# A change to a kernel

A Trainium2 kernel in raw Bass. Each change is traced through the code before it is run; then its result is given, and at the end why.

## The inputs

From the reference program:

~~~python
D_MODEL = 1024
BATCH = 1
SEQ = 512
DEPTH = 1
N_META = 16
D_SSD = D_MODEL
D_CONF = D_MODEL
D_MIX = D_SSD + D_CONF
SSD_HEADDIM = 64
SSD_HEADS = D_SSD // SSD_HEADDIM
SSD_GROUPS = 4
SSD_HPG = SSD_HEADS // SSD_GROUPS
SSD_STATE = 128
SSD_CONV = 4
SSD_CHUNK = 128
D_XBC = D_SSD + 2 * SSD_GROUPS * SSD_STATE
CONF_KERNEL = 31
D_IN = D_SSD + D_XBC + SSD_HEADS + 2 * D_CONF
PEER_HEADS = 8
PEER_NKEYS = 128
PEER_EXPERTS = PEER_NKEYS * PEER_NKEYS
PEER_DKEY = 256
PEER_TOPK = 16
PEER_BLOCK = 256
EPS = 1e-5
HEAD_DIM = 64
N_Q_HEADS = 8
N_KV_HEADS = 2
Q_REP = N_Q_HEADS // N_KV_HEADS
ATTN_WIDTH = N_Q_HEADS * HEAD_DIM
KV_WIDTH = N_KV_HEADS * HEAD_DIM
WINDOW = 128
ATTN_BLOCK = 128
N_GMLP_GROUPS = 8
GMLP_WIDTH = D_MODEL - ATTN_WIDTH
GMLP_GROUP_DIM = GMLP_WIDTH // N_GMLP_GROUPS
CHUNK = 128
MIX_WIDTH = ATTN_WIDTH + GMLP_WIDTH
IN_WIDTH = ATTN_WIDTH + 2 * KV_WIDTH + 2 * GMLP_WIDTH
N_EXPERTS = 32
TOP_K = 4
D_FF = D_MODEL
SWIGLU_LIMIT = 7.0
SWIGLU_ALPHA = 1.702
def setup_inputs(seed=0):
    out = dict(first_inputs(seed))
    for name, value in second_inputs(seed + 1).items():
        if name != "x":
            out[name + "_2"] = value
    return out
def setup_inputs(seed=0):
    import zlib
    import numpy as np
    out = dict(_drawn_inputs(seed))
    spreads = {}
    factors = {'ssd_conv_b': 2.778,
     'ssd_D': 10.657,
     'conf_conv_b': 3.146,
     'conf_ln_g': 2.779,
     'conf_ln_b': 5.152,
     'b_in_2': 3.62,
     'sinks_2': 49.815,
     'ln_v_g_2': 6.527,
     'ln_v_b_2': 24.121,
     'b_spatial_2': 4.153,
     'b_router_2': 4.347,
     'b_gate_2': 8.0,
     'b_up_2': 8.0,
     'b_down_2': 6.364,
     'ln2_b_2': 2.852,
     'ssd_norm_w': 2.751,
     'norm_ffn_w': 2.884,
     'b_out_2': 2.699}
    for name, (base, spread) in spreads.items():
        noise = np.random.default_rng([zlib.crc32(name.encode()), seed]).standard_normal(out[name].shape)
        drawn = base * np.exp(spread * noise) if base else spread * noise
        out[name] = __import__('jax').numpy.asarray(drawn.astype(out[name].dtype))
    for name, factor in factors.items():
        out[name] = (out[name] * factor).astype(out[name].dtype)
    return out
~~~

## The kernel

This version passes the check below. Parts that the changes do not touch are left out, as marked.

~~~python
from contextlib import ExitStack
import concourse.bass as bass
from concourse import mybir
F32 = mybir.dt.float32
F32R = mybir.dt.float32r
I32 = mybir.dt.int32
U32 = mybir.dt.uint32
BF16 = mybir.dt.bfloat16
ACT = mybir.ActivationFunctionType
ALU = mybir.AluOpType
AX = mybir.AxisListType
P = 128
# ... lines 13 to 15 left out
M = T // P
# ... lines 17 to 28 left out
PH = 8
# ... lines 30 to 63 left out
def stage_constants(nc, c):
    with Stage(nc, "const") as s:
        made = s.sem("made")
        with s.block() as block:
            @block.gpsimd
            def _(pool):
                pool.memset(c.ident[:], 0.0).then_inc(made, 1)
                pool.memset(c.ones[:], 1.0).then_inc(made, 1)
                pool.wait_ge(made, 2)
                pool.affine_select(out=c.ident[:], in_=c.ident[:], compare_op=ALU.not_equal, fill=1.0, base=0,
# ... lines 74 to 83 left out
def stage_norm_in(nc, c, a):
    with Stage(nc, "norm") as s:
        x = s.sb("x", [P, M + 1, D])
        junk = s.sb("junk", [P, D])
        wn = s.sb("wn", [P, KD])
        ss = s.sb("ss", [P, M + 1])
        root = s.sb("root", [P, M + 1])
# ... lines 91 to 95 left out
        squared, meaned, rooted, inverted, scaled = (s.sem(n) for n in ("squared", "meaned", "rooted", "inverted", "scaled"))
# ... lines 97 to 101 left out
        with s.block() as block:
# ... lines 103 to 112 left out
            def _(act):
                act.activation(warm[:], c.ones[:, 0:1], ACT.Sqrt)
                def squares(j, m):
                    n = P if m < M else META
                    act.wait_ge(loaded[m], 16)
                    act.activation(junk[0:n, :], x[0:n, m, :], ACT.Square,
                                   accum_out=ss[0:n, m:m + 1]).then_inc(squared, 1)
                def scale(j, m):
                    n = P if m < M else META
                    act.wait_ge(meaned, j + 1)
                    act.activation(root[0:n, m:m + 1], ss[0:n, m:m + 1], ACT.Sqrt).then_inc(rooted, 1)
                    act.wait_ge(inverted, j + 1)
                    act.activation(x[0:n, m, :], x[0:n, m, :], ACT.Copy, scale=root[0:n, m:m + 1]).then_inc(scaled, 1)
# ... lines 126 to 137 left out
            def _(dve):
                def root_of(j, m):
                    n = P if m < M else META
                    v, w = ss[0:n, m:m + 1], root[0:n, m:m + 1]
                    dve.wait_ge(squared, j + 1)
# ... lines 143 to 164 left out
            def _(pe):
                i = 0
                for j, m in enumerate((M, *range(M))):
                    n = P if m < M else META
                    pe.wait_ge(scaled, 1 + j)
                    for h in range(2):
                        if i >= 4:
                            pe.wait_ge(copied, i - 3)
                        for k in range(4):
                            t = pe.transpose(tp[:, i % 4, k, 0:n], x[0:n, m, (4 * h + k) * P:(4 * h + k + 1) * P],
                                             c.ident[0:n, 0:n])
                        t.then_inc(turned, 1)
                        i += 1
def stage_project(nc, c, a):
# ... lines 179 to 194 left out
    with Stage(nc, "proj") as s:
# ... lines 196 to 224 left out
        sig, a_out, g_ready, conv_end, tapped, chain = (s.sem(n) for n in ("sig", "a_out", "g_ready", "conv_end", "tapped", "chain"))
# ... lines 226 to 240 left out
        with s.block() as block:
# ... lines 242 to 263 left out
            def _(pe):
# ... lines 265 to 274 left out
                def turn_dt():
                    flat = dtT[:].rearrange("e h n -> e (h n)")
                    pe.wait_ge(*released(DT_TURN - 3))
                    for m in range(M + 1):
                        n, at = (META, 0) if m == 0 else (P, META + (m - 1) * P)
                        t = pe.transpose(ps[0:n, 7, 16 * m:16 * m + 16], flat[:, at:at + n], c.ident[0:HEADS, 0:HEADS])
# ... lines 281 to 372 left out
            def _(dve):
                step = chained(dve, chain)
# ... lines 375 to 468 left out
def stage_ssd(nc, c, a):
    CH = M + 1
    with Stage(nc, "ssd") as s:
# ... lines 472 to 496 left out
        aneg, dta_ok, cs_done, cs_ok, w_exp, chain, dve_w = (
            s.sem(n) for n in ("aneg", "dta_ok", "cs_done", "cs_ok", "w_exp", "chain", "dve_w"))
# ... lines 499 to 502 left out
        squared, sums, var, root, inv, spread, normed = (
            s.sem(n) for n in ("squared", "sums", "var", "root", "inv", "spread", "normed"))
# ... lines 505 to 512 left out
        with s.block() as block:
# ... lines 514 to 543 left out
            def _(pe):
# ... lines 545 to 554 left out
                def turn(ch):
# ... lines 556 to 558 left out
                    for h in range(2):
                        for k in range(4):
                            t = pe.transpose(X[0:n, h, k * P:(k + 1) * P], c.xbcT[:, 4 * h + k, at:at + n], c.ident[:])
# ... lines 562 to 584 left out
                def square_sums(n):
                    pe.wait_ge(squared, n + 1)
# ... lines 587 to 589 left out
                def turn_b(ch):
                    at, n = cols(ch)
                    pe.wait_ge(xdt_ok, ch + 1)
                    for g in range(GROUPS):
                        t = pe.transpose(X[0:n, 0, g * P:(g + 1) * P], c.xbcT[:, XT + g, at:at + n], c.ident[:])
# ... lines 595 to 599 left out
                def conf_spread():
                    pe.wait_ge(c_inv, 1)
                    for m in range(M):
                        mm = pe.matmul(tot[:, m * P:m * P + P], crstd[:, m:m + 1].to_broadcast([P, P]), c.ident[:],
# ... lines 604 to 649 left out
                for g in range(GROUPS):
                    for m in range(M):
                        n = GROUPS * m + g
                        mm = pe.matmul(wide[g][:, m * P:m * P + P], rstd[:, n:n + 1].to_broadcast([P, P]), c.ident[:],
# ... lines 654 to 656 left out
            def _(act):
# ... lines 658 to 667 left out
                def square(n):
# ... lines 669 to 673 left out
                    act.activation(sq[:, n % 4, :, :], c.yT[:, 2 * g:2 * g + 2, at:at + P], ACT.Square).then_inc(squared, 1)
# ... lines 675 to 703 left out
                act.wait_ge(var, 1)
                act.activation(rstd[:], rstd[:], ACT.Sqrt).then_inc(root, 1)
# ... lines 706 to 710 left out
            def _(dve):
                step = chained(dve, chain)
# ... lines 713 to 805 left out
                dve.tensor_scalar(rstd[:], y_sums, 1.0 / 256, EPS, ALU.mult, ALU.add).then_inc(var, 1)
                dve.wait_ge(root, 1)
# ... lines 808 to 815 left out
def stage_out_proj(nc, c, a):
    KT, RAW, RING = 2 * KD, 8, 6
    w_dram = rows(a["w_out"][0])
    with Stage(nc, "out1") as s:
# ... lines 820 to 827 left out
        (res_in, used, done, y_high, w_high, y_low, w_low, evicted, squared, meaned, rooted, inverted) = (
            s.sem(n) for n in ("res_in", "used", "done", "y_high", "w_high", "y_low", "w_low", "evicted", "squared",
# ... lines 830 to 832 left out
        with s.block() as block:
# ... lines 834 to 847 left out
            def _(act):
# ... lines 849 to 859 left out
                for m in range(M - 1):
                    v = c.rms[:, m:m + 1]
                    act.wait_ge(evicted, m + 1)
                    act.activation(w[:, m, :], c.h[:, m, :], ACT.Square, accum_out=v).then_inc(squared, 1)
# ... lines 864 to 900 left out
            def _(dve):
# ... lines 902 to 914 left out
                def root(m):
                    v = c.rms[:, m:m + 1]
                    dve.wait_ge(squared, m + 1)
# ... lines 918 to 920 left out
                for m in range(M):
                    evict(m)
                    if m >= 1:
                        root(m - 1)
def stage_token_norm(nc, c, a, name, dst, dstT=None, centre=False, norm=True, row_w=None, row_b=None, col_w=None,
                     save=None, first=None):
    src = c.h
    with Stage(nc, name) as s:
        junk = s.sb("junk", [P, 2, D])
# ... lines 930 to 936 left out
        (w_in, summed, meaned, centred, squared, var, root, inv, scaled, turned, copied, saved, chain) = (
            s.sem(n) for n in ("w_in", "summed", "meaned", "centred", "squared", "var", "root", "inv", "scaled",
                               "turned", "copied", "saved", "chain"))
        n_w = 16 * sum(v is not None for v in (row_w, row_b, col_w))
        with s.block() as block:
            @block.sync
            def _(sp):
# ... lines 944 to 951 left out
                if save is not None:
                    for m in range(M):
                        sp.wait_ge(scaled, m + 1)
                        sp.dma_start(tokens(save)[:, m, :], dst[:, m, :]).then_inc(saved, 16)
                    sp.wait_ge(saved, 16 * M)
            @block.scalar
            def _(act):
                if not norm:
                    return
                if centre:
                    for m in range(M):
                        act.activation(junk[:, m % 2, :], src[:, m, :], ACT.Copy, accum_out=stat[:, 0, m:m + 1]).then_inc(summed, 1)
                        act.wait_ge(summed, m + 1)
                for m in range(M):
                    if centre:
                        act.wait_ge(centred, m + 1)
                    act.activation(junk[:, m % 2, :], dst[:, m, :] if centre else src[:, m, :], ACT.Square,
                                   accum_out=stat[:, 1, m:m + 1]).then_inc(squared, 1)
                    act.wait_ge(squared, m + 1)
                act.wait_ge(var, 1)
                act.activation(stat[:, 1, :], stat[:, 1, :], ACT.Sqrt).then_inc(root, 1)
            @block.vector
            def _(dve):
                step = chained(dve, chain)
                if norm:
                    if centre:
                        dve.wait_ge(summed, M)
                        step(dve.tensor_scalar(stat[:, 0, :], stat[:, 0, :], 1.0 / D, None, ALU.mult))
                        for m in range(M):
                            dve.tensor_scalar(dst[:, m, :], src[:, m, :], stat[:, 0, m:m + 1], None,
                                              ALU.subtract).then_inc(centred, 1)
                    dve.wait_ge(squared, M)
                    dve.tensor_scalar(stat[:, 1, :], stat[:, 1, :], 1.0 / D, EPS, ALU.mult, ALU.add).then_inc(var, 1)
                    dve.wait_ge(root, 1)
# ... lines 986 to 988 left out
                for m in range(M if norm else 0):
                    x = (dst if centre else src)[:, m, :]
# ... lines 991 to 1016 left out
            def _(pe):
                if dstT is None:
                    return
                for i in range(2 * M):
# ... lines 1021 to 1025 left out
                    for k in range(4):
                        t = pe.transpose(tp[:, i % 4, k, :], dst[:, m, (4 * h + k) * P:(4 * h + k + 1) * P], c.ident[:])
# ... lines 1028 to 1037 left out
def stage_retrieve(nc, c, a):
# ... lines 1039 to 1051 left out
    with Stage(nc, "score") as s:
# ... lines 1053 to 1072 left out
        total = s.sb("total", [P, PH])
# ... lines 1074 to 1082 left out
        squared, meaned, rooted = (s.sem(n) for n in ("squared", "meaned", "rooted"))
        (keys_in, s_done, s_taken, s_used, chain, centred, exped, picks, turned, copied) = (
            s.sem(n) for n in ("keys_in", "s_done", "s_taken", "s_used", "chain", "centred",
# ... lines 1086 to 1096 left out
        with s.block() as block:
            @block.sync
            def _(sp):
# ... lines 1100 to 1108 left out
                saved = 0
                for i in range(R, TILES):
                    sp.wait_ge(w_l, i - R + 1)
                    load(i)
                    if saved < GROUPS_OF and early_index(G * saved + G - 1) + R + 1 <= i:
                        save(saved)
                        saved += 1
                for g in range(saved, GROUPS_OF):
# ... lines 1117 to 1128 left out
            def _(pe):
                def turn(m):
                    pe.wait_ge(normed, m + 1)
                    for h in range(2):
# ... lines 1133 to 1135 left out
                        for k in range(4):
                            t = pe.transpose(s_ps[:, i % 4, k, :], normal(m)[:, (4 * h + k) * P:(4 * h + k + 1) * P], c.ident[:])
# ... lines 1138 to 1189 left out
                for i in range(TILES):
# ... lines 1191 to 1194 left out
                    if i == turn_at:
                        pe.wait_ge(picks, UNITS)
                        pe.wait_ge(s_taken, 4 * UNITS)
                        for m in range(1, M):
                            for j in range(3):
                                t = pe.transpose(s_ps[:, m, j, :], pick[:, j, m, :], c.ident[:])
                            t.then_inc(turned, 1)
            @block.scalar
            def _(act):
# ... lines 1204 to 1209 left out
                def take(u):
                    if u >= 2:
                        act.wait_ge(s_used, u - 1)
                    for m in range(4):
                        act.wait_ge(s_done, 4 * u + m + 1)
                        act.activation(S[:, u % 2, m, :, :], s_ps[:, m, :, :], ACT.Copy).then_inc(s_taken, 1)
# ... lines 1216 to 1228 left out
                act.activation(xn[:, M - 2, :], c.h[:, M - 1, :], ACT.Square, accum_out=ms).then_inc(squared, 1)
# ... lines 1230 to 1238 left out
                for i in range(TILES):
                    evict(i)
                    if i in scored_at:
                        take(scored_at[i])
                    if i in exp_at:
                        u = exp_at[i]
                        act.wait_ge(centred, u + 1)
# ... lines 1246 to 1253 left out
            def _(dve):
                step = chained(dve, chain)
# ... lines 1256 to 1265 left out
                dve.wait_ge(squared, 1)
# ... lines 1267 to 1295 left out
                def share(u):
                    g = gate[:, u % 2, :, :]
                    dve.wait_ge(exped, u + 1)
                    step(dve.tensor_reduce(total[:], g, AX.X, ALU.add))
                    step(dve.reciprocal(total[:], total[:]))
                    out = pick[:, 2, :, 2 * TOPK * u:2 * TOPK * (u + 1)].rearrange("p m (k h) -> p m h k", h=2)
                    dve.tensor_tensor(out, g.rearrange("p (m h) k -> p m h k", m=M),
                                      total[:].rearrange("p (m h) -> p m h", m=M).unsqueeze(3).to_broadcast([P, M, 2, TOPK]),
                                      ALU.mult).then_inc(picks, 1)
                for u in range(UNITS):
# ... lines 1306 to 1320 left out
                    dve.tensor_tensor(gate[:, u % 2, :, :], best[:], best[:, :, 0:1].to_broadcast([P, PH, TOPK]),
                                      ALU.subtract).then_inc(centred, 1)
# ... lines 1323 to 1351 left out
def stage_gate_matrix(nc, c, a):
# ... lines 1353 to 1359 left out
    with Stage(nc, "gates") as s:
# ... lines 1361 to 1367 left out
        saved = [s.sem(f"saved{b}") for b in range(2)]
# ... lines 1369 to 1394 left out
        with s.block() as block:
# ... lines 1396 to 1462 left out
            def _(act):
                def early(t):
# ... lines 1465 to 1467 left out
                    if t == LOOPED:
                        act.wait_ge(saved[0], 16 * (BATCHES // 2))
# ... lines 1470 to 1486 left out
                def take(b, g):
                    n = R * per * b + g
                    act.wait_ge(g_done, n + (R + 1))
                    act.activation(out[:, b % 2, :, g * U:g * U + U],
                                   ps[:, g % R, :, :].rearrange("p t i -> p i t"), ACT.Copy).then_inc(taken, 1)
                    if n + R + 1 < ALL:
                        distance(n + R + 1)
                    if n + R < ALL:
                        tent(n + R)
# ... lines 1496 to 1503 left out
                for b in range(BATCHES):
                    if b >= 2:
                        act.wait_ge(saved[b % 2], 16 * (b // 2))
                    for g in range(per * R):
                        take(b, g)
# ... lines 1509 to 1522 left out
            def _(sp):
# ... lines 1524 to 1540 left out
                for b in range(BATCHES):
# ... lines 1542 to 1546 left out
                    if b == BATCHES - 1:
                        sp.wait_ge(saved[0], 16 * (BATCHES // 2))
# ... lines 1549 to 1553 left out
                    sp.dma_start(c.gates[b], out[:, b % 2, :, :].rearrange("p i t -> p (i t)")).then_inc(saved[b % 2], 16)
                for t in range(LOOPED, KEPT):
                    save(t)
                for b in range(2):
                    sp.wait_ge(saved[b], 16 * (BATCHES // 2))
# ... lines 1559 to 1561 left out
def stage_peer_experts(nc, c, a):
# ... lines 1563 to 1566 left out
    with Stage(nc, "experts") as s:
# ... lines 1568 to 1584 left out
        (wd_h, wd_l, wu_h, wu_l, hid_h, hid_l, new_h, new_l, h_done, gelued, gated, weighed, y_done, slotted, dotted,
         pair_bent, parted, added, paced, summed, squared) = (s.sem(n) for n in (
             "wd_h", "wd_l", "wu_h", "wu_l", "hid_h", "hid_l", "new_h", "new_l", "h_done", "gelued", "gated", "weighed",
             "y_done", "slotted", "dotted", "pair_bent", "parted", "added", "paced", "summed", "squared"))
        with s.block() as block:
# ... lines 1590 to 1624 left out
            def _(pool):
                pool.sem_inc(added, 4)
                def gather(it, r, u, e):
                    n, v = 2 * u + e, (2 * u + e) % 4
                    pool.wait_ge(added, it * 2 + (e + 1))
# ... lines 1630 to 1688 left out
            def _(act):
# ... lines 1690 to 1740 left out
                for m in range(M):
                    if m == 0:
                        act.wait_ge(added, 2 * STEPS + 4)
                    else:
                        act.wait_ge(summed, m)
                    act.activation(pair[:, m, 0:D], c.h[:, m, :], ACT.Square, accum_out=c.fin[:, m:m + 1]).then_inc(squared, 1)
            @block.vector
            def _(dve):
# ... lines 1749 to 1771 left out
                def project(nth, u, e):
# ... lines 1773 to 1775 left out
                    dve.scalar_tensor_tensor(out=d, in0=d, scalar=1.0, in1=c.x_first[:], op0=ALU.mult, op1=ALU.mult,
                                             accum_out=dot[:, u % 2, e:e + 1]).then_inc(dotted, 1)
# ... lines 1778 to 1780 left out
                def add(n, u, e):
                    if e == 0:
                        dve.wait_ge(parted, n)
                    dve.wait_ge(added, 2 * n + e + 2)
                    out = c.h[:, 0, :]
                    dve.scalar_tensor_tensor(out=out, in0=pair[:, (2 * u + e) % 4, D:2 * D], scalar=part[:, u % 2, e:e + 1],
                                             in1=out, op0=ALU.mult, op1=ALU.add).then_inc(added, 1)
# ... lines 1788 to 1830 left out
                for m in range(1, M):
                    out = c.h[:, m, :]
                    dve.tensor_tensor(out, out, Y[:, 2 * m - 2:2 * m, :].rearrange("p y n -> p (y n)"), ALU.add).then_inc(summed, 1)
# ... lines 1834 to 1839 left out
EXPERTS = 32
# ... lines 1841 to 1847 left out
def stage_project2(nc, c, a):
    WIDE, RAWS, RING = 256, 4, 2
    ORDER = ("gate", "gate", "kv", "q", "q", "u", "u")
    with Stage(nc, "proj2") as s:
# ... lines 1852 to 1867 left out
        (cb_in, rb_in, x_high, x_low, w_high, w_low, v_done, g_done, c_done, taken, added, gelued, chain, root,
         var) = (s.sem(n) for n in ("cb_in", "rb_in", "x_high", "x_low", "w_high", "w_low", "v_done", "g_done",
                                    "c_done", "taken", "added", "gelued", "chain", "root", "var"))
# ... lines 1871 to 1878 left out
        with s.block() as block:
# ... lines 1880 to 1892 left out
            def _(pe):
# ... lines 1894 to 1906 left out
                def turn(m):
                    pe.wait_ge(scaled, m + 1)
                    for h in range(2):
# ... lines 1910 to 1912 left out
                        for k in range(4):
                            mm = pe.transpose(tp(i)[:, k, :], c.h[:, m, (4 * h + k) * P:(4 * h + k + 1) * P], c.ident[:])
# ... lines 1915 to 1918 left out
                for n, kind in enumerate(ORDER):
# ... lines 1920 to 1935 left out
                    if n == 3:
                        pe.wait_ge(taken, 2)
                        for m in range(M):
                            mm = pe.transpose(ps[:, 4, m * P:m * P + P], vT[:, m * P:m * P + P], c.ident[:])
                        mm.then_inc(v_done, 1)
            @block.scalar
            def _(act):
# ... lines 1943 to 1950 left out
                def take(i):
                    out, t = chans[i]
                    act.wait_ge(c_done, i + 1)
                    act.activation(out, ps[:, 5 + i % 3, :], ACT.Identity if i < 6 else ACT.Gelu_apprx_tanh,
                                   bias=cb[:, t:t + 1]).then_inc(taken, 1)
# ... lines 1956 to 1969 left out
                for m in range(M):
                    act.wait_ge(added, m + 1)
                    act.activation(c.gtok[:, m, :], c.gtok[:, m, :], ACT.Gelu_apprx_tanh).then_inc(gelued, 1)
                act.wait_ge(cb_in, 16)
                take(0)
                take(1)
                split(4)
                take(2)
                act.wait_ge(var, 1)
                act.activation(stat[:, 1, :, :], stat[:, 1, :, :], ACT.Sqrt).then_inc(root, 1)
                take(3)
                split(5)
                take(4)
                take(5)
                split(6)
                for i in range(6, 10):
                    take(i)
            @block.vector
            def _(dve):
                step = chained(dve, chain)
# ... lines 1990 to 2019 left out
                for m in range(M):
                    dve.wait_ge(g_done, M + m + 1)
                    dve.tensor_tensor(c.gtok[:, m, :], ps[:, m, :], rb[:, P:P + 512], ALU.add).then_inc(added, 1)
# ... lines 2023 to 2025 left out
                mean, var_ = (stat[:, i, :, :].rearrange("p m g -> p (m g)") for i in range(2))
                dve.wait_ge(gelued, M)
                low(4)
                step(dve.tensor_reduce(mean, g3, AX.X, ALU.add))
                step(dve.tensor_scalar(mean, mean, 1.0 / 64, None, ALU.mult))
                step(dve.tensor_tensor(g3, g3, mean.unsqueeze(2).to_broadcast([P, M * GG, 64]), ALU.subtract))
                step(dve.tensor_tensor(sq3, g3, g3, ALU.mult))
                step(dve.tensor_reduce(var_, sq3, AX.X, ALU.add))
                dve.tensor_scalar(var_, var_, 1.0 / 64, EPS, ALU.mult, ALU.add).then_inc(var, 1)
                low(5)
                dve.wait_ge(root, 1)
# ... lines 2037 to 2042 left out
                dve.tensor_copy(c.vtok[:], ps[:, 4, :].rearrange("p (m d) -> p m d", m=M)).then_inc(added, 1)
def stage_attention(nc, c, a):
# ... lines 2045 to 2047 left out
    with Stage(nc, "attn") as s:
# ... lines 2049 to 2060 left out
        (masked, sink_in, ws_in, bs_in, s_done, maxed, exped, probs, chain, turned, pt_ok, o_done, o_taken, s_read,
         g_done, g_taken, ws_ok, bb_in, pre_ok) = (s.sem(n) for n in (
             "masked", "sink_in", "ws_in", "bs_in", "s_done", "maxed", "exped", "probs", "chain", "turned", "pt_ok",
# ... lines 2064 to 2068 left out
        with s.block() as block:
# ... lines 2070 to 2096 left out
            def _(pe):
# ... lines 2098 to 2107 left out
                def turn(i):
                    n, _ = unit(i)
                    pe.wait_ge(probs, i + 1)
                    for j in range(2):
                        if i >= 1:
                            pe.wait_ge(pt_ok, 2 * i - 1 + j)
                        for t in range(2):
                            for b in range(2):
                                if n > 0 or b == 1:
                                    x = pe.transpose(X[:, j, 2 * t + b, :], sc[:, i % DEEP, 2 * t + j, b * P:b * P + P], c.ident[:])
# ... lines 2118 to 2151 left out
            def _(act):
                def exps(i):
# ... lines 2154 to 2156 left out
                    for r in range(4):
                        act.activation(sc[:, b, r, lo:lo + width], sc[:, b, r, lo:lo + width], ACT.Exp,
                                       bias=top[:, b, 0, r:r + 1], accum_out=top[:, b, 2, r:r + 1])
# ... lines 2160 to 2182 left out
            def _(dve):
                step = chained(dve, chain)
# ... lines 2185 to 2234 left out
CHUNK = 512
RAW = 4
AHEAD = 3
def chunk_view(w, q):
    return w.rearrange("p (k n) -> p k n", n=CHUNK if q < 4 else D)
# ... lines 2240 to 2243 left out
def stage_mix_route(nc, c, a):
# ... lines 2245 to 2247 left out
    with Stage(nc, "route") as s:
# ... lines 2249 to 2256 left out
        mean = s.sb("mean", [P, M])
# ... lines 2258 to 2295 left out
        (gain_in, wr_in, br_in, bd_in, bias_in, cleared, made, used, done, y_high, w_high, y_low, w_low,
         bias_high, bd_high, chain, summed, centred, squared, var, root, scaled, saved) = (s.sem(n) for n in (
             "gain_in", "wr_in", "br_in", "bd_in", "bias_in", "cleared", "made", "used", "done",
             "y_high", "w_high", "y_low", "w_low", "bias_high", "bd_high", "chain", "summed", "centred", "squared", "var", "root",
             "scaled", "saved"))
        (turned, copied_a, copied_v, l_done, l_copied, flipped, shifted, exped, mem_ok, ranked, hot_ok, table_ok,
         own_ok, own_turned, slots_ok, slot_ok, ge_ok, ge_turned, ge_high) = (s.sem(n) for n in (
             "turned", "copied_a", "copied_v", "l_done", "l_copied", "flipped", "shifted", "exped", "mem_ok", "ranked",
             "hot_ok", "table_ok", "own_ok", "own_turned", "slots_ok", "slot_ok", "ge_ok", "ge_turned", "ge_high"))
# ... lines 2305 to 2315 left out
        ranks, total = acc[:, 0, 0, 0:M * EXPERTS], acc[:, 0, 0, M * EXPERTS:(M + 1) * EXPERTS]
# ... lines 2317 to 2319 left out
        with s.block() as block:
            @block.sync
            def _(sp):
# ... lines 2323 to 2326 left out
                sp.dma_start(gain[:], a["ln1_g_2"].to_broadcast([P, D])).then_inc(gain_in, 16)
                sp.dma_start(shift[:], a["ln1_b_2"].to_broadcast([P, D])).then_inc(gain_in, 16)
# ... lines 2329 to 2340 left out
                for m in range(M):
                    sp.wait_ge(scaled, m + 1)
                    sp.dma_start(tokens(c.h_rows)[:, m, :], c.h[:, m, :]).then_inc(saved, 16)
                sp.wait_ge(saved, 16 * M)
            @block.gpsimd
            def _(pool):
# ... lines 2347 to 2356 left out
                pool.wait_ge(squared, M)
                pool.memset(c.xg, 0.0).then_inc(cleared, 1)
                pool.wait_ge(cleared, 2)
                pool.wait_ge(saved, 16 * M)
# ... lines 2361 to 2367 left out
            def _(pe):
# ... lines 2369 to 2378 left out
                def turn(m):
                    pe.wait_ge(scaled, m + 1)
                    for h in range(2):
                        for k in range(4):
                            t = pe.transpose(turned_half(m, h)[:, k, :], c.h[:, m, (4 * h + k) * P:(4 * h + k + 1) * P],
                                             c.ident[:])
# ... lines 2385 to 2392 left out
                def flip(m):
                    pe.wait_ge(l_copied, m + 1)
                    pe.transpose(acc[:, m, 1, 0:EXPERTS], lT[:, m, :], c.ident[0:EXPERTS, 0:EXPERTS]).then_inc(flipped, 1)
                for m in range(M):
                    for n in range(2):
                        pe.matmul(acc[:, m, n, :], c.ident[:], c.h[:, m, n * 512:n * 512 + 512], start=True, stop=False)
# ... lines 2399 to 2425 left out
                pe.matmul(total, c.ones[:], prior[:, M, :], start=True, stop=True).then_inc(ranked, 1)
                for i in range(ENTRIES):
                    pe.wait_ge(hot_ok, i // EK + 1)
# ... lines 2429 to 2432 left out
                pe.matmul(own_row, own[:, 0:1], c.ident[:], start=True, stop=True).then_inc(own_turned, 1)
                pe.wait_ge(ge_ok, 1)
                for m in range(M):
                    t = pe.transpose(ge_rows[:, m * P:m * P + P], ge[:, m, :, :].rearrange("p i e -> p (i e)"), c.ident[:])
                t.then_inc(ge_turned, 1)
            @block.scalar
            def _(act):
# ... lines 2440 to 2451 left out
                def summed_rows(m):
                    act.wait_ge(done, m + 1)
                    act.activation(c.h[:, m, :], acc[:, m, :, :].rearrange("p n t -> p (n t)"), ACT.Copy,
                                   accum_out=mean[:, m:m + 1]).then_inc(summed, 1)
                def squares(m):
                    act.wait_ge(centred, m + 1)
                    act.activation(c.xg[:, 0, :], c.h[:, m, :], ACT.Square, bias=mean[:, m:m + 1],
                                   accum_out=rstd[:, m:m + 1]).then_inc(squared, 1)
                    act.wait_ge(var, m + 1)
                    act.activation(rstd[:, m:m + 1], rstd[:, m:m + 1], ACT.Sqrt).then_inc(root, 1)
# ... lines 2462 to 2483 left out
            def _(dve):
                step = chained(dve, chain)
# ... lines 2486 to 2503 left out
                dve.wait_ge(gain_in, 32)
                def centre(m):
                    dve.wait_ge(summed, m + 1)
                    dve.tensor_scalar(mean[:, m:m + 1], mean[:, m:m + 1], -1.0 / D, None, ALU.mult).then_inc(centred, 1)
                    dve.wait_ge(centred, m + 1)
                    step(dve.scalar_tensor_tensor(out=centred_rows(m), in0=c.h[:, m, :], scalar=mean[:, m:m + 1], in1=gain[:],
                                                  op0=ALU.add, op1=ALU.mult))
                def scale(m):
                    v = rstd[:, m:m + 1]
                    dve.wait_ge(squared, m + 1)
                    dve.tensor_scalar(v, v, 1.0 / D, EPS, ALU.mult, ALU.add).then_inc(var, 1)
                    dve.wait_ge(root, m + 1)
# ... lines 2516 to 2521 left out
                for m in range(M):
                    centre(m)
# ... lines 2524 to 2553 left out
                step(dve.tensor_scalar(nbi[:, 0, :], total, float(P - 1), None, ALU.add))
# ... lines 2555 to 2571 left out
                for m in range(M):
# ... lines 2573 to 2579 left out
                    dve.tensor_tensor(entry[:, e, 1, :], blk_hot[:, e, :], flat_gate[:, e].unsqueeze(2).to_broadcast(few),
                                      ALU.mult).then_inc(hot_ok, 1)
# ... lines 2582 to 2601 left out
def stage_experts(nc, c, a, out):
# ... lines 2603 to 2605 left out
    PIECE = KD * CHUNK // 2
    STARTED = 2 * RAW
    with Stage(nc, "moe") as s:
# ... lines 2609 to 2612 left out
        bias = c.bias
        pick = s.sb("pick", [P, P], F32R)
        slot, xg, y = c.slot, c.xg, c.y
        x_hi = s.sb("x_hi", [P, KD, P], F32R)
        x_lo = s.sb("x_lo", [P, KD, P], F32R)
        ga = s.sb("ga", [P, CHUNK])
        up = s.sb("up", [P, CHUNK])
        sg = s.sb("sg", [P, CHUNK])
        hid = s.sb("hid", [P, CHUNK])
        hid_hi = s.sb("hid_hi", [P, KD, P], F32R)
        hid_lo = s.sb("hid_lo", [P, KD, P], F32R)
        last = s.sb("last", [P, 3], I32)
        source = s.sb("source", [P, 2], I32)
        token = s.sb("token", [P, M])
        token_hot = s.sb("token_hot", [P, M, P], F32R)
        mean = s.sb("mean", [P, M])
        rstd = s.sb("rstd", [P, M])
        warm = s.sb("warm", [P, 1])
        GU = s.ps("GU", [P, 4, CHUNK])
# ... lines 2632 to 2641 stand in the diff
        last_gate = last[:, 2:3].bitcast(F32)
        last_hi, last_lo = w_hi[0][:, 0:D], w_lo[0][:, 0:D]
        raw_in = [s.sem(f"raw_in{i}") for i in range(RAW)]
        gathered = c.gathered
        (slotted, filed, paced, picked, x_done, x_high, x_low, w_high, w_low, piece_done,
         g_ok, sig, h_chain, h_ok, turned, h_high, h_low, y_ok, stored) = (s.sem(n) for n in (
             "slotted", "filed", "paced", "picked", "x_done", "x_high", "x_low", "w_high", "w_low",
             "piece_done", "g_ok", "sig", "h_chain", "h_ok", "turned", "h_high", "h_low", "y_ok", "stored"))
        def n_blocks(eng):
            return eng.value_load(c.owner[0:1, NBLK:NBLK + 1], min_val=1, max_val=BLOCKS)
        def owner_of(eng, j):
            return eng.value_load(c.owner[0:1, ds(j, 1)], min_val=0, max_val=EXPERTS - 1)
        def chunk_of(it, u, q):
            i = CHUNKS * u + q
            return i % RAW, it * (2 * CHUNKS // RAW) + i // RAW
        def piece_of(r, p):
            return raw[r][:, p % 2 * PIECE:(p % 2 + 1) * PIECE]
        def h_turned(half):
            return GU[:, 2 * half, :].rearrange("p (f t) -> p f t", f=HT)
# ... lines 2661 to 2666 left out
        def total(m, h):
            if m < 2:
                return GU[:, 2 * m + h, :]
            if m == 2:
                return X[:, h, :, :].rearrange("p k t -> p (k t)")
            return Y[:, h, :]
        def total_row(m):
            if m < 2:
                return GU[:, 2 * m:2 * m + 2, :].rearrange("p a n -> p (a n)")
            if m == 2:
                return X[:].rearrange("p h k t -> p (h k t)")
            return Y[:].rearrange("p a n -> p (a n)")
        with s.block() as block:
            @block.sync
            def _(sp):
# ... lines 2682 to 2705 left out
                sp.wait_ge(all_stored, 1)
# ... lines 2707 to 2710 left out
                sp.dma_start(gain, a["ln2_g_2"].to_broadcast([P, D])).then_inc(gain_in, 16)
                sp.dma_start(shift, a["ln2_b_2"].to_broadcast([P, D])).then_inc(gain_in, 16)
                for m in range(M):
                    sp.wait_ge(finished, m + 1)
                    sp.dma_start(tokens(out)[:, m, :], result(m)).then_inc(saved, 16)
                sp.wait_ge(saved, 16 * M)
            @block.gpsimd
            def _(pool):
# ... lines 2719 to 2731 left out
                pool.memset(y[:, 1, :], 0.0).then_inc(zero_ok, 1)
                pool.tensor_copy(last[:], c.slots[:, ds(n - 1, 1), :].rearrange("p o w -> p (o w)")).then_inc(last_ok, 1)
                pool.wait_ge(zero_ok, 1)
                pool.wait_ge(last_ok, 1)
# ... lines 2736 to 2759 left out
                pool.sem_inc(all_stored, 1)
                pool.tensor_copy(token[:, 0:1], last[:, 0:1]).then_inc(token_ok, 1)
                pool.wait_ge(token_ok, 1)
                for m in range(1, M):
                    pool.tensor_scalar(token[:, m:m + 1], token[:, 0:1], float(-P * m), None, ALU.add).then_inc(token_ok, 1)
                pool.wait_ge(token_ok, M)
                for m in range(M):
                    pool.tensor_scalar(token_hot[:, m, :], c.count[:], token[:, m:m + 1], None,
                                       ALU.is_equal).then_inc(hot_ok, 1)
                pool.wait_ge(hot_ok, M)
            @block.tensor
            def _(pe):
                n = n_blocks(pe)
                def turn(b, nth):
                    pe.wait_ge(gathered[b], nth * 16 + 16)
                    for h in range(2):
                        for k in range(4):
                            t = pe.transpose(X[:, h, k, :], xg[:, b, (4 * h + k) * P:(4 * h + k + 1) * P], c.ident[:])
                    t.then_inc(x_done, 1)
                def turn_hidden(j, half):
                    pe.wait_ge(h_ok, j * 2 + (half + 1))
                    for f in range(HT):
                        t = pe.transpose(h_turned(half)[:, f, :], hid[:, f * P:f * P + P], c.ident[:])
                    t.then_inc(turned, 1)
                turn(0, 0)
                def block_of(it, u):
                    j = it * 2 + u
                    with pe.If(j < n):
                        pe.wait_ge(x_low, j + 1)
                        pe.wait_ge(picked, j + 1)
                        for p in range(PIECES):
# ... lines 2791 to 2798 left out
                            if q < 4:
                                out = GU[:, q, :]
                                if not second:
                                    o = D * (q % 2) + CHUNK * (q // 2)
                                    pe.matmul(out, pick[:], bias[:, o:o + CHUNK], start=True, stop=False)
# ... lines 2804 to 2808 left out
                            else:
                                for f in range(2):
                                    if p == 9 and f == 1:
                                        turn_hidden(j, 1)
                                    h = HT * (q - 4) + 2 * second + f
                                    for b in range(2):
                                        cols = slice(b * CHUNK, (b + 1) * CHUNK)
                                        pe.matmul(Y[:, b, :], hid_hi[:, h, :], hi[:, f, cols], start=(h == 0), stop=False)
                                        pe.matmul(Y[:, b, :], hid_hi[:, h, :], lo[:, f, cols], start=False, stop=False)
                                        mm = pe.matmul(Y[:, b, :], hid_lo[:, h, :], hi[:, f, cols], start=False, stop=(h == KD - 1))
                            mm.then_inc(piece_done, 1)
                            if p == 5:
                                turn_hidden(j, 0)
                            if p == 9:
                                with pe.If(j + 1 < n):
                                    turn(1 - u, it + u)
                        if u == 0:
                            block_of(it, 1)
                with pe.Fori(0, NBLK // 2) as it:
                    block_of(it, 0)
                def bias_sums(m):
                    for h in range(2):
                        pe.matmul(total(m, h), c.geT[:, m, :], c.bd[:, h * CHUNK:(h + 1) * CHUNK], start=True, stop=False)
# ... lines 2832 to 2839 stand in the diff
                pe.wait_ge(hot_ok, M)
                pe.wait_ge(last_low, 2)
                for m in range(3):
                    last_block(m)
                bias_sums(3)
                last_block(3)
            @block.scalar
            def _(act):
                n = n_blocks(act)
                def high(it, u, p, first=False):
                    r, nth = chunk_of(it, u, p // 2)
                    if p % 2 == 0:
                        act.wait_ge(raw_in[r], nth * 16 + 16)
                    if not first:
                        act.wait_ge(piece_done, it * (2 * PIECES) + (PIECES * u + p + 1 - RING))
                    act.activation(w_hi[p % RING][:], piece_of(r, p), ACT.Copy).then_inc(w_high, 1)
                def x_part(nth):
                    act.wait_ge(x_done, nth + 1)
                    act.activation(x_hi[:, 0:4, :], X[:, 0, :, :], ACT.Copy)
# ... lines 2859 to 2870 left out
                def block_of(it, u):
                    j = it * 2 + u
                    with act.If(j < n):
# ... lines 2874 to 2884 left out
                        with act.If(j + 1 < n):
                            high(it + u, 1 - u, 0)
                            x_part(j + 1)
                            for p in range(1, RING):
                                high(it + u, 1 - u, p)
                            act.wait_ge(piece_done, j * PIECES + PIECES)
                            act.wait_ge(filed, j + 1)
                            for b in range(2):
                                ins = act.activation(y[:, u, b * CHUNK:(b + 1) * CHUNK], Y[:, b, :], ACT.Copy,
                                                     scale=slot[:, u, 2:3].bitcast(F32))
                            ins.then_inc(y_ok, 1)
                        if u == 0:
                            block_of(it, 1)
                with act.Fori(0, NBLK // 2) as it:
                    block_of(it, 0)
                act.activation(warm[:], c.ones[:, 0:1], ACT.Sqrt)
                act.wait_ge(last_ok, 1)
                act.wait_ge(piece_done, n * PIECES)
                for b in range(2):
# ... lines 2904 to 2911 stand in the diff
                    act.wait_ge(var, m + 1)
                    act.activation(rstd[:, m:m + 1], rstd[:, m:m + 1], ACT.Sqrt).then_inc(root, 1)
            @block.vector
            def _(dve):
                n = n_blocks(dve)
                def low(it, u, p):
                    r, _ = chunk_of(it, u, p // 2)
                    dve.wait_ge(w_high, it * (2 * PIECES) + (PIECES * u + p + 1))
                    dve.tensor_tensor(w_lo[p % RING][:], piece_of(r, p), w_hi[p % RING][:].bitcast(F32),
                                      ALU.subtract).then_inc(w_low, 1)
                def x_part(nth):
                    dve.wait_ge(x_high, nth + 1)
                    dve.tensor_tensor(x_lo[:, 0:4, :], X[:, 0, :, :], x_hi[:, 0:4, :].bitcast(F32), ALU.subtract)
                    dve.tensor_tensor(x_lo[:, 4:8, :], X[:, 1, :, :], x_hi[:, 4:8, :].bitcast(F32), ALU.subtract).then_inc(x_low, 1)
                def pick_bias(j):
                    e = owner_of(dve, j)
                    dve.tensor_tensor(pick[:], c.ident[:, ds(e, 1)].to_broadcast([P, P]),
                                      c.ident[:, ds(e + EXPERTS, 1)].to_broadcast([P, P]), ALU.add).then_inc(picked, 1)
                def gate(j, half):
                    dve.wait_ge(piece_done, j * PIECES + (4 * half + 2))
                    dve.tensor_scalar(ga[:], GU[:, 2 * half, :], LIMIT, None, ALU.min).then_inc(g_ok, 1)
# ... lines 2933 to 2961 left out
                        low(it, u, 9)
                        gate(j, 1)
                        low(it, u, 10)
                        unit(j, 1)
                        low(it, u, 11)
                        hidden(j, 1)
                        with dve.If(j + 1 < n):
                            pick_bias(j + 1)
                            low(it + u, 1 - u, 0)
                            x_part(j + 1)
                            for p in range(1, RING):
                                low(it + u, 1 - u, p)
                        if u == 0:
                            block_of(it, 1)
                with dve.Fori(0, NBLK // 2) as it:
                    block_of(it, 0)
                step = chained(dve, chain)
                def first_row(m):
                    h = c.h[:, m, :]
# ... lines 2981 to 2991 stand in the diff
                    dve.wait_ge(centred, m + 1)
                    step(dve.scalar_tensor_tensor(out=result(m), in0=c.h[:, m, :], scalar=mean[:, m:m + 1], in1=gain,
                                                  op0=ALU.add, op1=ALU.mult))
                def scale(m):
                    v = rstd[:, m:m + 1]
                    dve.wait_ge(squared, m + 1)
                    dve.tensor_scalar(v, v, 1.0 / D, EPS, ALU.mult, ALU.add).then_inc(var, 1)
                    dve.wait_ge(root, m + 1)
                    step(dve.reciprocal(v, v))
                    dve.scalar_tensor_tensor(out=result(m), in0=result(m), scalar=v, in1=shift, op0=ALU.mult,
                                             op1=ALU.add).then_inc(finished, 1)
                dve.wait_ge(last_ok, 1)
                first_row(0)
                for b in range(2):
                    cols = slice(b * CHUNK, (b + 1) * CHUNK)
                    dve.wait_ge(last_high, b + 1)
                    dve.scalar_tensor_tensor(out=last_lo[:, cols], in0=Y[:, b, :], scalar=last_gate,
                                             in1=last_hi[:, cols].bitcast(F32), op0=ALU.mult,
                                             op1=ALU.subtract).then_inc(last_low, 1)
                for m in range(1, M):
# ... lines 3012 to 3021 stand in the diff
        c = Common(nc, ctx)
        c.stream(ctx)
        stage_constants(nc, c)
        with ExitStack() as mixed:
            c.yT = c.sb(mixed, "yT", [P, 2 * KD, T])
            with ExitStack() as front:
                c.front(front)
                c.w_in = [nc.alloc_semaphore(f"w_in{i}") for i in range(4)]
                with ExitStack() as tmp:
                    c.u_hi = c.sb(tmp, "u_hi", [P, KD, TA], F32R)
                    c.u_lo = c.sb(tmp, "u_lo", [P, KD, TA], F32R)
                    stage_norm_in(nc, c, a)
                    stage_project(nc, c, a)
                c.out_in = [nc.alloc_semaphore(f"out_in{k}") for k in range(OUT_AHEAD)]
                stage_ssd(nc, c, a)
            c.tile_in = [nc.alloc_semaphore(f"tile_in{i}") for i in range(TILES_AHEAD)]
            c.ffn_in = nc.alloc_semaphore("ffn_in")
            stage_out_proj(nc, c, a)
# ... lines 3040 to 3063 left out
class Common:
    def __init__(self, nc, ctx):
        self.nc = nc
        self.ident = self.sb(ctx, "ident", [P, P])
# ... lines 3068 to 3095 left out
    def routed(self, ctx):
        self.ahead = [self.nc.alloc_semaphore(f"ahead{q}") for q in range(AHEAD)]
        self.raw = ([self.sb(ctx, f"raw{i}", [P, KD * CHUNK])[:] for i in range(RAW - 1)]
# ... lines 3099 to 3116 left out
def layout(inputs):
# ... lines 3118 to 3158 left out
    chunks = np.empty((EXPERTS, 6, P, KD * CHUNK), np.float32)
    for q in range(4):
        half = (v["w_gate_2"], v["w_up_2"])[q % 2][0][:, :, q // 2 * CHUNK:(q // 2 + 1) * CHUNK]
        chunks[:, q] = half.reshape(EXPERTS, KD, P, CHUNK).transpose(0, 2, 1, 3).reshape(EXPERTS, P, -1)
    for q in range(2):
        half = v["w_down_2"][0][:, q * CHUNK:(q + 1) * CHUNK, :]
# ... lines 3165 to 3177 left out
~~~

## The check

Each version is built for the chip and then run in the instruction-level simulator with its race detector on. The run must end, and the outputs must be finite and agree with the reference within bounds. A version can fail by a data race, a semaphore race, a deadlock, NaN or inf, wrong values, a read of memory that it has not written, or a refusal by the build. The simulator fills memory that was never written with NaN and refuses most reads of bytes that still belong to an earlier tile.

## Change 1, to the kernel above

~~~diff
--- before.py
+++ after.py
@@ -2632,10 +2632,10 @@
         Y = s.ps("Y", [P, 2, CHUNK])
         X = s.ps("X", [P, 2, 4, P])
         loaded = [s.sem(f"loaded{m}") for m in range(M)]
-        (zero_ok, last_ok, all_stored, gain_in, last_high, last_low, token_ok, hot_ok, chain, added, folded, ready,
+        (zero_ok, last_ok, all_stored, gain_in, last_high, last_low, token_ok, hot_ok, chain, added, folded,
          summed, centred, squared, var, root, finished, saved) = (s.sem(n) for n in (
              "zero_ok", "last_ok", "all_stored", "gain_in", "last_high", "last_low", "token_ok", "hot_ok", "chain", "added",
-             "folded", "ready", "summed", "centred", "squared", "var", "root", "finished", "saved"))
+             "folded", "summed", "centred", "squared", "var", "root", "finished", "saved"))
         sum_src = tokens(c.sum_rows)
         gain, shift = raw[3][:, 0:D], raw[3][:, D:2 * D]
         junk = [raw[3][:, (2 + i) * D:(3 + i) * D] for i in range(2)]
@@ -2832,8 +2832,10 @@
                 def last_block(m):
                     for h in range(2):
                         pe.matmul(total(m, h), token_hot[:, m, :], last_hi[:, h * CHUNK:(h + 1) * CHUNK], start=False, stop=False)
-                        mm = pe.matmul(total(m, h), token_hot[:, m, :], last_lo[:, h * CHUNK:(h + 1) * CHUNK],
-                                       start=False, stop=True)
+                        pe.matmul(total(m, h), token_hot[:, m, :], last_lo[:, h * CHUNK:(h + 1) * CHUNK], start=False, stop=False)
+                    pe.wait_ge(added, m + 1)
+                    for h in range(2):
+                        mm = pe.matmul(total(m, h), c.ident[:], c.h[:, m, h * CHUNK:(h + 1) * CHUNK], start=False, stop=True)
                     mm.then_inc(folded, 1)
                 for m in range(3):
                     bias_sums(m)
@@ -2904,8 +2906,8 @@
                     act.activation(last_hi[:, b * CHUNK:(b + 1) * CHUNK], Y[:, b, :], ACT.Copy,
                                    scale=last_gate).then_inc(last_high, 1)
                 for m in range(M):
-                    act.wait_ge(ready, m + 1)
-                    act.activation(junk[0], c.h[:, m, :], ACT.Copy, accum_out=mean[:, m:m + 1]).then_inc(summed, 1)
+                    act.wait_ge(folded, m + 1)
+                    act.activation(c.h[:, m, :], total_row(m), ACT.Copy, accum_out=mean[:, m:m + 1]).then_inc(summed, 1)
                     act.wait_ge(centred, m + 1)
                     act.activation(junk[1], c.h[:, m, :], ACT.Square, bias=mean[:, m:m + 1],
                                    accum_out=rstd[:, m:m + 1]).then_inc(squared, 1)
@@ -2981,11 +2983,6 @@
                     dve.wait_ge(loaded[m], 16)
                     dve.scalar_tensor_tensor(out=h, in0=h, scalar=ALPHA, in1=sum_row(m), op0=ALU.mult,
                                              op1=ALU.add).then_inc(added, 1)
-                def other_rows(m):
-                    h = c.h[:, m, :]
-                    dve.wait_ge(folded, m + 1)
-                    dve.wait_ge(added, m + 1)
-                    dve.tensor_tensor(h, h, total_row(m), ALU.add).then_inc(ready, 1)
                 def centre(m):
                     dve.wait_ge(summed, m + 1)
                     dve.tensor_scalar(mean[:, m:m + 1], mean[:, m:m + 1], -1.0 / D, None, ALU.mult).then_inc(centred, 1)
@@ -3012,10 +3009,9 @@
                     first_row(m)
                 dve.wait_ge(gain_in, 32)
                 for m in range(M):
-                    other_rows(m)
+                    centre(m)
                     if m >= 1:
                         scale(m - 1)
-                    centre(m)
                 scale(M - 1)
 def program(nc, a, out):
     with ExitStack() as ctx:
~~~

### Trace

1. The hunks, in order.
 - Hunk 1 (2632): semaphore `ready` is dropped from the tuple and from the name list; the other names keep matching positions.
 - Hunk 2 (2832): in `last_block(m)` the `last_lo` matmul becomes `stop=False`. The PE then waits `added >= m + 1` and runs two matmuls of `c.ident` with `c.h[:, m, ...]` into `total(m, h)`. `folded` moves to the second of them.
 - Hunk 3 (2904): ACT waits `folded` instead of `ready`, reads `total_row(m)` in PSUM and writes `c.h[:, m, :]`, with the sum still going to `mean[:, m:m + 1]`. `junk[0]` loses this use.
 - Hunk 4 (2981): DVE's `other_rows` is removed, and with it the waits on `folded` and `added` and the increment of `ready`.
 - Hunk 5 (3012): the DVE loop body becomes `centre(m)`, then `scale(m - 1)` if m >= 1. It was `other_rows(m)`, `scale(m - 1)`, `centre(m)`.

2. Does a use of `ready` survive? The printed uses were `other_rows` and the ACT wait, and both are gone. The name list has 18 names after the edit: 11 from `zero_ok` to `folded`, then `summed, centred, squared, var, root, finished, saved`. The target tuple has the same 18. Nothing is left unbound in the printed lines.

3. Are the new matmul operands legal? `c.ident[:]` is the [P, P] identity. `c.h[:, m, h * CHUNK:(h + 1) * CHUNK]` is [128, 512], one bank of fp32 output. `stage_mix_route` issues `pe.matmul(acc[:, m, n, :], c.ident[:], c.h[:, m, n * 512:n * 512 + 512], start=True, stop=False)`, the same operand pair and width. Both operands are in SBUF. The group on `total(m, h)` is opened by `bias_sums(m)` with `start=True`, so the identity matmul adds h to it. The value is therefore the same sum that `other_rows` formed.

4. Is `c.h[:, m, :]` complete when the PE reads it? The writer is `first_row(m)`, ending in `.then_inc(added, 1)`, run in order m = 0, 1, 2, 3 on DVE. `first_row(0)` comes right after `dve.wait_ge(last_ok, 1)`, and the others come after the two `last_low` instructions. The PE wait `added >= m + 1` for m = 0..3 needs 1, 2, 3, 4, and only this instruction raises `added`. On its side DVE waits `loaded[m]`, `last_high` and `last_ok`; none of these printed waits depends on `folded`. So the PE reaches `folded` = 4 without help from the later loop.

5. Can ACT overwrite `c.h` under the PE, or read a bank that is being written? `folded` sits on the h = 1 identity matmul. The Trainium skill's TensorE page says matmuls start and complete in program order, so h = 0 and every earlier matmul of that m have finished. The banks are GU 0-1 for m = 0, GU 2-3 for m = 1, X for m = 2 and Y for m = 3, so while ACT reads one pair the PE works on another. For m = 3, `bias_sums(3)` restarts Y after `pe.wait_ge(last_low, 2)`. The second `last_low` itself waited on `last_high` = 2, so both earlier readers of Y are done. ACT may read PSUM and write SBUF. No conflict is found here.

6. Does the statistics loop still advance with the new DVE order? ACT's body for one m, from the diff and the two printed lines after it at the same depth, is:
 - `act.wait_ge(folded, m + 1)`, the copy, `summed` + 1
 - `act.wait_ge(centred, m + 1)`, Square, `squared` + 1
 - `act.wait_ge(var, m + 1)`, Sqrt, `root` + 1

 The last wait is inside the `for m in range(M)` loop: it uses m and is indented with the other body lines. DVE's loop now runs `centre(0)`, `centre(1)`, `scale(0)`, `centre(2)`, `scale(1)`, `centre(3)`, `scale(2)`, and afterwards `scale(M - 1)`.

7. First trip by hand, all values starting at 0.
 - PE: `folded` reaches 1 after m = 0, and later 4.
 - ACT m = 0: `folded >= 1` is met; the copy raises `summed` to 1; ACT waits `centred >= 1`.
 - DVE `centre(0)`: `dve.wait_ge(summed, 1)` is met, `centred` becomes 1, and the fused op writes `result(0)`.
 - ACT m = 0: Square raises `squared` to 1. ACT then stands at `act.wait_ge(var, 1)`.
 - DVE, second trip (m = 1): `centre(1)` begins with `dve.wait_ge(summed, m + 1)`, which is `summed >= 2`. The value is 1.
 - `summed` goes to 2 only with ACT's copy for m = 1, which lies behind `act.wait_ge(var, 1)` in the ACT stream.
 - `var` goes to 1 only in `scale(0)`: `dve.tensor_scalar(v, v, 1.0 / D, EPS, ALU.mult, ALU.add).then_inc(var, 1)`. That lies behind `centre(1)` in the DVE stream.

 ACT waits on DVE and DVE waits on ACT, with `summed` = 1 and `var` = 0.

8. Could another increment break this cycle? In the printed code of this stage, `summed` is raised only by the ACT copy and `var` only by `scale`; both are this stage's own semaphores from `s.sem(n)`. The waits are on each engine's own stream, which runs in program order, so no timing lets a later instruction overtake. In the old order the second trip ran `other_rows(1)`, `scale(0)`, `centre(1)`. `other_rows(1)` needed only `folded` and `added`, so `scale(0)` could answer `var >= 1` before anything asked for `summed >= 2`. Removing `other_rows` was harmless by itself; swapping the remaining two calls closes the cycle.

9. What else follows? SP waits `finished >= 1`, which `scale(0)` would raise, so it never gets a first output row to store. A middle trip (m = 2) and the last are not reached. The locations of `sum_row` and `result` are in left-out lines, and the verdict does not need them.

10. Weighing. Operands, bank use and the `added`/`folded` handshakes show no fault before this point. The cycle between `act.wait_ge(var, 1)` and `dve.wait_ge(summed, 2)` is met on every schedule, at the second trip of the closing loop. The forecast is a hang: ACT, DVE and SP stop in the final normalisation and the run does not end.

Verdict before the run: it deadlocks (chance of passing: 2 in 100).

### Result

The version deadlocked.

~~~text
DeadlockException: Deadlock detected!
simulate(): machine quiescent with 19 timeline(s) still parked — deadlock:
  Core 0: DVE waits for ACT, ACT waits for DVE.
  The program has branches, so an instruction said to be still to come may never run.
  Core 0: DVE is stuck at I-17272 (TensorS
~~~

## Trying a fix

Step 7 found this fault. The message's "DVE waits for ACT, ACT waits for DVE" fits its cycle: `summed >= 2` on DVE against `var >= 1` on ACT. The line of `I-17272` is cut off after "TensorS"; likely it is the `tensor_scalar` of `centre(1)`.

~~~diff
--- before.py
+++ after.py
@@ -3010,7 +3010,7 @@
                 dve.wait_ge(gain_in, 32)
                 for m in range(M):
-                    centre(m)
                     if m >= 1:
                         scale(m - 1)
+                    centre(m)
                 scale(M - 1)
 def program(nc, a, out):
~~~

`scale(m - 1)` now raises `var` to m before `centre(m)` asks for `summed >= m + 1`, so ACT can pass its Sqrt and copy the next row. The identity matmuls and the ACT copy from PSUM stay. The wait chain `added`, `folded`, `summed`, `centred` orders every access to `c.h`. The hang may have hidden a race over `result(m)`, whose place is not printed, or a small shift in rounding; neither looks likely. Chance of passing: 91 in 100.

The patched version passed the check.

The pass confirms that `scale(m - 1)` ahead of `centre(m)` cures the hang, and no race over `result(m)` showed; the patched version was not run on a chip. No extra wait is added. The patch gives up only the swapped call order in hunk 5; the identity matmuls and the ACT copy from PSUM stay, though no run tested each alone. No other printed place needs mending.

## Why change 1 failed

Each engine's stream runs in order, so the instruction that answers the other engine's current wait has to come before a wait that only the other engine's next trip can meet. The rule comes from the code. Before the change, `scale(m - 1)` stood ahead of `centre(m)` and protected these lines.

A chip would be harmed too (not run): the Trainium skill's page on debugging hangs lists an unsatisfiable set of semaphore waits as a cause of a hang.

The trace in hindsight. The forecast was right and by the right cause; step 7 decided it. Recounted: 18 semaphore names in step 2, and the call order in step 6, both hold. Step 5 closed the bank question on the printed `total` and `total_row`, and the patched version keeps those accesses and passes, which fits. The pass also bears out step 8: `other_rows` stays removed and only the order of the two remaining calls was put back. Step 9 left `sum_row` and `result` to left-out lines, and nothing rested on them.

To carry over. When the calls of a software-pipelined loop are reordered, whether or not one is removed, step both engines' streams through the second trip with semaphore values, and check that the work answering the other engine's current wait comes before any wait on that engine's next iteration.
